# A change to a kernel

A Trainium2 kernel in Tile. Each change is traced through the code before it is run; then its result is given, and at the end why.

## The inputs

From the reference program:

~~~python
D_MODEL = 2048
BATCH = 1
SEQ = 512
DEPTH = 1
N_META = 16
CHUNK = 64
BLOCK = 128
PAD = BLOCK - N_META
CONV_W = 4
EPS = 1e-6
NEG = -1e30
DN_HEADS = 6
DN_DK = 128
DN_DV = 128
GLA_HEADS = 5
GLA_DK = 64
GLA_DV = 128
GLA_RANK = 16
GLA_NORMALIZER = 16.0
FOX_HEADS = 5
FOX_D = 128
DN_W = DN_HEADS * DN_DV
DN_KW = DN_HEADS * DN_DK
GLA_KW = GLA_HEADS * GLA_DK
GLA_W = GLA_HEADS * GLA_DV
FOX_W = FOX_HEADS * FOX_D
MIX_W = DN_W + GLA_W + FOX_W
DN_CONV_CH = 2 * DN_KW + DN_W
COL_SIZES = (DN_KW, DN_KW, DN_W, DN_W, DN_HEADS, DN_HEADS,
             GLA_KW, GLA_KW, GLA_W, GLA_W, GLA_RANK,
             FOX_W, FOX_W, FOX_W, FOX_W, FOX_HEADS)
IN_COLS = sum(COL_SIZES)
kernel_name = 'hymba_style_deltanet_gla_fox_hybrid'
_drawn_inputs = setup_inputs
def setup_inputs(seed: int = 0) -> dict:
    key = jax.random.key(seed)
    ks = jax.random.split(key, 16)
    f32 = jnp.float32
    x = jax.random.normal(ks[0], (BATCH, SEQ, D_MODEL), f32)
    meta_tokens = jax.random.normal(ks[1], (N_META, D_MODEL), f32)
    norm_w = 1.0 + 0.02 * jax.random.normal(ks[2], (DEPTH, D_MODEL), f32)
    w_in = jax.random.normal(ks[3], (DEPTH, D_MODEL, IN_COLS), f32) * D_MODEL ** -0.5
    conv_w = jax.random.normal(ks[4], (DEPTH, CONV_W, DN_CONV_CH), f32) * CONV_W ** -0.5
    a_log = jnp.log(jax.random.uniform(ks[5], (DEPTH, DN_HEADS), f32, 1.0, 16.0))
    dt = jnp.exp(jax.random.uniform(ks[6], (DEPTH, DN_HEADS), f32, math.log(1e-3), math.log(1e-1)))
    dt_bias = dt + jnp.log(-jnp.expm1(-dt))
    dn_norm_w = 1.0 + 0.02 * jax.random.normal(ks[7], (DEPTH, DN_DV), f32)
    w_gk2 = jax.random.normal(ks[8], (DEPTH, GLA_RANK, GLA_KW), f32) * GLA_RANK ** -0.5
    b_gk = 0.1 * jax.random.normal(ks[9], (DEPTH, GLA_KW), f32)
    gla_norm_w = 1.0 + 0.02 * jax.random.normal(ks[10], (DEPTH, GLA_DV), f32)
    b_f = 2.0 + 0.5 * jax.random.normal(ks[11], (DEPTH, FOX_HEADS), f32)
    w_out = jax.random.normal(ks[12], (DEPTH, MIX_W, D_MODEL), f32) * (MIX_W ** -0.5) * (2 * DEPTH) ** -0.5
    final_norm_w = 1.0 + 0.02 * jax.random.normal(ks[13], (D_MODEL,), f32)
    return {'x': x, 'meta_tokens': meta_tokens, 'norm_w': norm_w, 'w_in': w_in, 'conv_w': conv_w,
            'a_log': a_log, 'dt_bias': dt_bias, 'dn_norm_w': dn_norm_w, 'w_gk2': w_gk2,
            'b_gk': b_gk, 'gla_norm_w': gla_norm_w, 'b_f': b_f, 'w_out': w_out,
            'final_norm_w': final_norm_w}
def setup_inputs(seed=0):
    import zlib
    import numpy as np
    out = dict(_drawn_inputs(seed))
    spreads = {}
    factors = {'norm_w': 4.449,
     'a_log': 4.117,
     'dn_norm_w': 8.0,
     'b_gk': 5.891,
     'gla_norm_w': 8.0,
     'b_f': 4.113,
     'final_norm_w': 2.774}
    for name, (base, spread) in spreads.items():
        noise = np.random.default_rng([zlib.crc32(name.encode()), seed]).standard_normal(out[name].shape)
        drawn = base * np.exp(spread * noise) if base else spread * noise
        out[name] = jnp.asarray(drawn.astype(out[name].dtype))
    for name, factor in factors.items():
        out[name] = (out[name] * factor).astype(out[name].dtype)
    return out
~~~

## The kernel

This version passes the check below. Parts that the changes do not touch are left out, as marked.

~~~python
from contextlib import ExitStack
import concourse.bass as bass
import concourse.tile as tile
from concourse import mybir
from concourse._compat import with_exitstack
from concourse.masks import make_identity
F32 = mybir.dt.float32
F32R = mybir.dt.float32r
I32 = mybir.dt.int32
U8 = mybir.dt.uint8
BF16 = mybir.dt.bfloat16
AF = mybir.ActivationFunctionType
ALU = mybir.AluOpType
PSUM = bass.MemoryType.PSUM
DRAM = bass.MemoryType.DRAM
P = 128
D = 2048
KT = D // P
NM = 16
S = 512
T = NM + S
HT = T // 2
NB = S // P
EPS = 1e-6
H = 3
NN = NB * H
# ... lines 27 to 45 stand in the diff
        for what, start in (("dk", 768), ("dv", 1536), ("dq", 0)):
            for h in range(H * g, H * g + H):
                add((what, h), run(start + P * h, P))
# ... lines 49 to 68 stand in the diff
    pool = lambda n, b, **kw: ctx.enter_context(tc.tile_pool(name=n, bufs=b, **kw))
    cst = pool("cst", 1)
    hp = pool("hp", 2 * KT)
    wp = pool("wp", 2)
    zp = pool("zp", 11)
    six = pool("six", 8)
    wk = pool("wk", 2)
# ... lines 76 to 85 stand in the diff
        if name in dbg:
            nc.sync.dma_start(out=dbg[name], in_=ap)
    ident = cst.tile([P, P], F32, name="ident")
    make_identity(nc, ident)
    ones = t15("ones", (P, P))
    G.memset(ones, 1.0)
    eps_c = cst.tile([P, 1], F32, name="eps_c")
    G.memset(eps_c, EPS)
    cpk = cst.tile([P, 419], F32, name="cpk")
    nwc, cwc = cpk[:, 0:16], cpk[:, 16:88].rearrange("p (b w) -> p b w", w=4)
    mcc, dnw, glw, bgk, wgk = cpk[:, 88:94], cpk[:, 94:95], cpk[:, 95:96], cpk[:, 96:99], cpk[:, 99:419]
    nc.scalar.dma_start(out=cpk[:, 0:16], in_=consts[:, 0:16])
    gsc = cst.tile([P, T], BF16, name="gsc")
    G.memset(gsc, 1.0)
    G.memset(gsc[:, 0:1], 0.0)
    G.memset(gsc[:, NM:].rearrange("p (b t) -> p b t", b=NB)[:, :, 0:1], 0.0)
# ... lines 102 to 108 stand in the diff
        V.tensor_scalar_mul(dnws, dnw, float(P) ** -0.5)
    def load_half(src, name):
        raw = wp.tile([P, 1024], F32, tag="raw", name=f"raw{name}")
        nc.sync.dma_start(out=raw, in_=src)
        hi = wp.tile([P, 1024], F32R, tag="hi", name=f"whi{name}")
        lo = wp.tile([P, 1024], F32R, tag="lo", name=f"wlo{name}")
        split(raw, hi, lo)
        return hi, lo
    def split(raw, hi, lo):
        with tc.high_priority(offset=1000000):
# ... lines 119 to 157 stand in the diff
        for j in range(2):
            k = 2 * c + j
            if c == 0:
                nc.sync.dma_start(out=t[:, j], in_=xT[:, k])
                if j == 0:
                    wq.append(first_quarter(0, 0))
            elif j == 0:
                nc.sync.dma_start(out=t, in_=xT[:, k : k + 2, :])
            xh.append(part(f"xh{k}", T))
            xl.append(part(f"xl{k}", T))
            A.activation(xh[k], t[:, j], AF.Copy, scale=nwc[:, k : k + 1])
            V.scalar_tensor_tensor(out=xl[k], in0=t[:, j], scalar=nwc[:, k : k + 1],
                                   in1=xh[k].bitcast(F32), op0=ALU.mult, op1=ALU.subtract)
# ... lines 171 to 190 stand in the diff
            G.tensor_tensor(out=xs[c], in0=xs[c], in1=xs[c], op=ALU.mult)
        else:
            A.activation(xs[c], xs[c], AF.Square)
# ... lines 194 to 206 stand in the diff
            if scale is None:
                V.tensor_tensor(out=o, in0=p_[rows], in1=rstd[rows, t0 : t0 + n], op=ALU.mult)
            else:
                V.scalar_tensor_tensor(out=o, in0=p_[rows], scalar=scale, in1=rstd[rows, t0 : t0 + n],
                                       op0=ALU.mult, op1=ALU.mult)
    def silu(dst, src, name):
        n = src.shape[-1]
        t = row(f"st{name}")[:, :T]
        t = t[:, :n]
        G.tensor_scalar_max(t, src, LOW)
        A.activation(t, t, AF.Exp, scale=-1.0)
# ... lines 218 to 227 stand in the diff
    gd = drp.tile([17, T], F32, name="gd")
    gcol = cst.tile([P, 5, 17], F32, name="gcol")
    def gates():
        esc = cst.tile([P, 1], F32, name="esc")
        A.activation(esc[gr], mcc[gr, 2:3], AF.Exp)
        V.tensor_scalar(gt[gr], misc[gr], mcc[gr, 0:1], mcc[gr, 1:2], ALU.add, ALU.mult)
        V.scalar_tensor_tensor(out=ga[gr], in0=gt[gr], scalar=-1.0, in1=gt[gr], op0=ALU.mult, op1=ALU.min)
        A.activation(ga[gr], ga[gr], AF.Exp)
        A.activation(ga[gr], ga[gr], AF.Ln, bias=1.0)
        V.scalar_tensor_tensor(out=gt[gr], in0=gt[gr], scalar=0.0, in1=ga[gr], op0=ALU.min, op1=ALU.subtract)
        V.tensor_scalar(gt[gr], gt[gr], esc[gr], mcc[gr, 3:4], ALU.mult, ALU.max)
        V.tensor_scalar(scm[gr], gsc[gr], mcc[gr, 4:5], mcc[gr, 5:6], ALU.mult, ALU.add)
        V.tensor_tensor_scan(ga[gr], scm[gr], gt[gr], 0.0, ALU.mult, ALU.add)
        nc.scalar.dma_start(out=gd, in_=ga[gr])
        pt = psm.tile([P, 512], F32, tag="m", name="ptg")
        for b in range(NB):
            PE.transpose(pt[:, b * 17 : b * 17 + 17], ga[gr, NM + b * P : NM + (b + 1) * P], ident[gr, gr])
        PE.transpose(pt[:NM, 4 * 17 : 5 * 17], ga[gr, 0:NM], ident[gr, gr])
        V.tensor_copy(gcol[:, 0:4, :], pt[:, : 4 * 17].rearrange("p (b r) -> p b r", b=4))
# ... lines 247 to 262 stand in the diff
        p_, t0, n = parts[0]
        z = row(f"z{kind}{h}")[:, :T]
        V.tensor_tensor(out=z[:, :S], in0=p_, in1=rstd[:, t0 : t0 + n], op=ALU.mult)
        if t is None:
            t = zp.tile([P, S], F32, tag="zs", name=f"zs{kind}{h}")
        silu(t, z[:, :S], f"{kind}{h}")
        zs[kind, h] = t
    def bsl(b):
        return slice(NM + b * P, NM + (b + 1) * P)
    def dn_keys(g):
        st = {}
        hs = range(H * g, H * g + H)
        kT = six.tile([P, H, T], F32, tag="six", name=f"kT{g}")
        for j, h in enumerate(hs):
            conv_silu(("dk", h), 6 + h, kT[:, j])
        gb = six.tile([P, H, T], F32, tag="six", name=f"gb{g}")
        nc.scalar.dma_start(out=gb, in_=gd[6 + H * g : 6 + H * g + H, :].partition_broadcast(P))
        kd = six.tile([P, NN, P], F32, tag="six", name=f"kd{g}")
        at = six.tile([P, NN, P], F32, tag="six", name=f"at{g}")
        an = six.tile([P, NN, P], F32, tag="six", name=f"an{g}")
        sk = wk.tile([P, 5, H], F32, tag="sk", name=f"sk{g}")
        kdm = t15(f"kdm{g}", (NM, H, P))
        anm = wk.tile([NM, H, NM], F32, tag="anm", bufs=1, name=f"anm{g}")
        atm = wk.tile([NM, H, NM], F32, tag="atm", bufs=1, name=f"atm{g}")
        cols = wk.tile([P, 4, 5, H], F32, tag="cols", name=f"cols{g}")
# ... lines 288 to 290 left out
        for b in (4, 0, 1, 2, 3):
# ... lines 292 to 303 left out
            for j in range(H):
                dst = kd[:, b * H + j, :] if b < 4 else kdm[:, j, :]
# ... lines 306 to 309 left out
        A.activation(tmp, sk, AF.Ln, bias=eps_c)
        A.activation(br, tmp, AF.Exp, scale=-0.5)
# ... lines 312 to 322 left out
        for b in (4, 0, 1, 2, 3):
            r = NM if b == 4 else P
            ts = slice(0, NM) if b == 4 else bsl(b)
            pg = psm.tile([P, 512], F32, tag="m", name=f"pg{g}{b}")
# ... lines 327 to 331 left out
            for j in range(H):
                dst = an[:, b * H + j, :] if b < 4 else anm[:, j, :]
                V.scalar_tensor_tensor(out=dst, in0=pg[:r, j * r : (j + 1) * r], scalar=nb2[:r, b, j : j + 1],
                                       in1=e2[:r, j, :r], op0=ALU.mult, op1=ALU.mult)
        st.update(kT=kT, kd=kd, at=at, an=an, kdm=kdm, anm=anm, br=br, nbg=nbg)
        return st
    def dn_inverse(g, st):
        an, anm = st["an"], st["anm"]
        ab = six.tile([NN * 4 + H, 1024], F32, tag="six", name=f"ab{g}")
# ... lines 341 to 360 left out
        G.affine_select(out=a3, in_=a3, pattern=[[1, 32], [-1, 32]], base=0, channel_multiplier=0,
                        compare_op=ALU.is_gt, fill=0.0)
        G.affine_select(out=a3, in_=a3, pattern=[[1, 32], [-1, 32]], base=0, channel_multiplier=0,
                        compare_op=ALU.not_equal, fill=1.0)
        sc2 = drp.tile([NN * 4 + H, 1024], F32, tag="sc2", name=f"sc2{g}", bufs=2)
        nc.scalar.dma_start(out=sc2, in_=ab)
        iv = six.tile([P, 4, NN, 32], F32, tag="six", name=f"iv{g}")
# ... lines 368 to 388 left out
        uf = six.tile([P, NN, P], F32, tag="six", name=f"uf{g}")
# ... lines 390 to 395 left out
        for q in range(2):
# ... lines 397 to 407 left out
            A.copy(m2, pn)
            pu = psm.tile([64, 6, 64], F32, tag="m", name=f"pu{g}{q}")
            for n in ns:
                PE.matmul(pu[:, n - q * 6, :], b64[:, n - q * 6, :], m2[:, n - q * 6, :], start=True, stop=True)
            V.tensor_copy(uf[0:64, q * 6 : q * 6 + 6, 64:128], pu)
        st.update(um=um, uf=uf)
    def dn_values(g, st):
        vp = six.tile([P, NN, P], F32, tag="six", name=f"vp{g}")
        vpm = t15(f"vpm{g}", (NM, H, P))
        br = st["br"]
        for j in range(H):
            h = H * g + j
            v = row(f"v{h}")[:, :T]
            conv_silu(("dv", h), 12 + h, v)
            pv = psm.tile([P, 512], F32, tag="m", name=f"pv{h}")
            for b in range(NB):
                PE.transpose(pv[:, b * P : (b + 1) * P], v[:, bsl(b)], ident)
            for b in range(NB):
                V.tensor_scalar_mul(vp[:, b * H + j, :], pv[:, b * P : (b + 1) * P], br[:, b, j : j + 1])
            pv2 = psm.tile([P, 512], F32, tag="m", name=f"pvm{h}")
            PE.transpose(pv2[:NM, :P], v[:, 0:NM], ident)
            V.tensor_scalar_mul(vpm[:, j, :], pv2[:NM, :P], br[:NM, 4, j : j + 1])
        st.update(vp=vp, vpm=vpm)
# ... lines 431 to 437 stand in the diff
        br, nbg = st["br"], st["nbg"]
        py = psm.tile([P, 512], F32, tag="m", name=f"pym{g}")
        for j in range(H):
            PE.matmul(py[:NM, j * P : (j + 1) * P], st["um"][:NM, j, :NM], st["vpm"][:, j, :], start=True, stop=True)
        ym = t15(f"ym{g}")
        A.copy(ym[:NM], py[:NM, : H * P].rearrange("p (h d) -> p h d", h=H))
        p0 = psm.tile([P, 512], F32, tag="m", name=f"ps0{g}")
        for j in range(H):
            PE.matmul(p0[:, j * P : (j + 1) * P], st["kdm"][:, j, :], ym[:NM, j, :], start=True, stop=True)
        sst = t15(f"s0{g}")
        A.copy(sst, p0[:, : H * P].rearrange("p (h d) -> p h d", h=H))
        sq_ = wk.tile([P, NB, H], F32, tag="sqq", name=f"sqq{g}")
        so_ = wk.tile([P, NB, H], F32, tag="soo", name=f"soo{g}")
        f_ = wk.tile([P, 2, NB, H], F32, tag="ff", name=f"ff{g}")
        for b in range(NB):
            ts = bsl(b)
            p1 = psm.tile([P, 512], F32, tag="m", name=f"pa{g}{b}")
            p2 = psm.tile([P, 512], F32, tag="m", name=f"pq{g}{b}")
            for j in range(H):
                PE.matmul(p1[:, j * P : (j + 1) * P], kT[:, j, ts], qT[:, j, ts], start=True, stop=True)
            for j in range(H):
                PE.transpose(p2[:, j * P : (j + 1) * P], qT[:, j, ts], ident)
                sq = wk.tile([P, P], BF16, tag="sq", name=f"sqq{g}{b}{j}")
# ... lines 461 to 489 left out
            po = psm.tile([P, 512], F32, tag="m", name=f"po{g}{b}")
# ... lines 491 to 505 left out
            for j in range(H):
                A.activation(on[:, j, :], po[:, j * P : (j + 1) * P], AF.Copy, scale=f1[:, j : j + 1])
            pt = psm.tile([P, 512], F32, tag="m", name=f"pt{g}{b}")
            for j in range(H):
                PE.transpose(pt[:, j * P : (j + 1) * P], on[:, j, :], ident)
            for j in range(H):
                o = zs["dz", H * g + j][:, b * P : (b + 1) * P]
                V.scalar_tensor_tensor(out=o, in0=pt[:, j * P : (j + 1) * P], scalar=dnws[:, 0:1], in1=o,
                                       op0=ALU.mult, op1=ALU.mult)
            if b < NB - 1:
                sst = sn
    def tok_values(parts, name, t512, t16):
        v = row(f"v{name}")[:, :T]
        evac(parts, v)
        pv = psm.tile([P, 512], F32, tag="m", name=f"pv{name}")
        for b in range(NB):
            PE.transpose(pv[:, b * P : (b + 1) * P], v[:, bsl(b)], ident)
        A.copy(t512, pv[:, :512])
        pw = psm.tile([P, 512], F32, tag="m", name=f"pw{name}")
        PE.transpose(pw[:NM, :P], v[:, 0:NM], ident)
        A.copy(t16, pw[:NM, :P])
    kts, qts, ats = [], [], []
    def gla_pair(p):
        R = P if p < 2 else 64
# ... lines 530 to 540 stand in the diff
            tok_values(inproj(("gv", 2 * p + e)), f"g{2 * p + e}", vt[:, e], vm[:, e])
        u = row(f"gu{p}")[:, :T][:R]
# ... lines 543 to 549 stand in the diff
        A.activation(t, t, AF.Exp)
        A.activation(t, t, AF.Ln, bias=1.0)
        V.scalar_tensor_tensor(out=u, in0=u, scalar=0.0, in1=t, op0=ALU.min, op1=ALU.subtract)
        V.tensor_tensor_scan(gc, gsc[:R], u, 0.0, ALU.mult, ALU.add)
        SC = 1.0 / 16.0
        k4, q4, g4 = (a[:, NM:].rearrange("p (b t) -> p b t", b=NB) for a in (kT, qT, gc))
        n_n = ne * NB
        a32 = wk.tile([P, 8, 32], F32, tag="a32", bufs=1, name=f"a32{p}")
        G.memset(a32, 0.0)
        at = ats[0]
        def scores(s, li):
            npair = S // (2 * s)
            kx, qx = kts[li % 2][:R], qts[li % 2][:R]
            v4 = lambda t_: t_.rearrange("p (n h s) -> p n h s", h=2, s=s)
            gv, kv, qv = v4(gc[:, NM:]), v4(kT[:, NM:]), v4(qT[:, NM:])
            kxv, qxv = v4(kx), v4(qx)
            if s == 0:
                return
            d = wk.tile([P, S], F32, tag="gd", name=f"gdd{p}{li}")[:R]
            dv = v4(d)
            ref = gv[:, :, 0, s - 1 : s].to_broadcast([R, npair, s])
            V.tensor_tensor(out=dv[:, :, 1, :], in0=gv[:, :, 1, :], in1=ref, op=ALU.subtract)
            if s > 1:
                V.tensor_tensor(out=dv[:, :, 0, :], in0=ref, in1=gv[:, :, 0, :], op=ALU.subtract)
                A.activation(d, d, AF.Exp, scale=SC)
                V.tensor_tensor(out=kxv[:, :, 0, :], in0=kv[:, :, 0, :], in1=dv[:, :, 0, :], op=ALU.mult)
            else:
                A.activation(dv[:, :, 1, :], dv[:, :, 1, :], AF.Exp, scale=SC)
                kx = kT[:, NM:]
            V.tensor_tensor(out=qxv[:, :, 1, :], in0=qv[:, :, 1, :], in1=dv[:, :, 1, :], op=ALU.mult)
# ... lines 580 to 604 stand in the diff
                    for q in range(2):
                        sl = slice(64 * q, 64 * q + 32)
                        V.tensor_copy(at[sl, en, 64 * q + 32 : 64 * q + 64],
                                      ps[sl, : NB * 32].rearrange("p (n c) -> p n c", c=32))
                else:
                    m = lmk[:, li - 2, :].unsqueeze(1).to_broadcast([P, NB, 32])
                    V.copy_predicated(a32[:, en], m, ps[:, : NB * 32].rearrange("p (n c) -> p n c", c=32))
        for r in range(4):
            sl = slice(32 * r, 32 * r + 32)
            A.copy(at[sl, :n_n, sl], a32[sl, :n_n])
        dd = row(f"gkd{p}")[:, :S][:R]
        d4 = dd.rearrange("p (b t) -> p b t", b=NB)
        V.tensor_tensor(out=d4, in0=g4[:, :, P - 1 : P].to_broadcast([R, NB, P]), in1=g4, op=ALU.subtract)
        A.activation(dd, dd, AF.Exp, scale=SC)
        G.tensor_tensor(out=d4, in0=d4, in1=k4, op=ALU.mult)
        kdt = row(f"kdt{p}")[:, :S].rearrange("p (b d) -> p b d", b=NB)
        pk = psm.tile([P, 512], F32, tag="m", name=f"pkd{p}")
        for b in range(NB):
            PE.transpose(pk[:, b * P : b * P + R], dd[:, b * P : (b + 1) * P], ident[:R, :R])
        A.copy(kdt[:, :, :R], pk.rearrange("p (b d) -> p b d", b=NB)[:, :, :R])
        dm = wk.tile([P, NM], F32, tag="gdm", name=f"gdm{p}")[:R]
        V.tensor_tensor(out=dm, in0=gc[:, NM - 1 : NM].to_broadcast([R, NM]), in1=gc[:, :NM], op=ALU.subtract)
        A.activation(dm, dm, AF.Exp, scale=SC)
        V.tensor_tensor(out=dm, in0=dm, in1=kT[:, :NM], op=ALU.mult)
# ... lines 629 to 634 left out
        G.tensor_tensor(out=qd, in0=qd, in1=qT[:, NM:], op=ALU.mult)
# ... lines 636 to 638 left out
        for e in range(ne):
            rr = slice(64 * e, 64 * e + 64)
# ... lines 641 to 644 left out
        for b in range(NB - 1):
            pn = psm.tile([P, 512], F32, tag="m", name=f"pgn{p}{b}")
            for e in range(ne):
                rr = slice(64 * e, 64 * e + 64)
                PE.matmul(pn[rr, :P], kdt[:, b, rr], vt[:, e, b * P : (b + 1) * P], start=True, stop=True)
            sn = wk.tile([P, P], F32, tag="gst", bufs=5, name=f"gsn{p}{b}")[:R]
            V.scalar_tensor_tensor(out=sn, in0=ss[-1], scalar=eg[:, b : b + 1], in1=pn[:R, :P],
                                   op0=ALU.mult, op1=ALU.add)
            ss.append(sn)
        po = [psm.tile([P, 512], F32, tag="m", name=f"pgo{p}{e}") for e in range(ne)]
        for e in range(ne):
            rr = slice(64 * e, 64 * e + 64)
            for b in range(NB):
                bs = slice(b * P, (b + 1) * P)
                PE.matmul(po[e][:, bs], at[:, e * NB + b, :], vt[:, e, bs], start=True, stop=False)
                PE.matmul(po[e][:, bs], qd[rr, bs], ss[b][rr, :], start=False, stop=True)
        for e in range(ne):
            f = wk.tile([P, NB], F32, tag="gso", name=f"gso{p}{e}")
            for b in range(NB):
                sq = wk.tile([P, P], BF16, tag="sq", name=f"gsq{p}{b}{e}")
                A.activation(sq, po[e][:, b * P : (b + 1) * P], AF.Square, accum_out=f[:, b : b + 1])
            A.activation(f, f, AF.Ln, scale=1.0 / P, bias=eps_c)
            A.activation(f, f, AF.Exp, scale=-0.5)
            on = qk[:, e, :S]
            for b in range(NB):
                A.activation(on[:, b * P : (b + 1) * P], po[e][:, b * P : (b + 1) * P], AF.Copy, scale=f[:, b : b + 1])
            pt = psm.tile([P, 512], F32, tag="m", name=f"pgt{p}{e}")
            for b in range(NB):
                PE.transpose(pt[:, b * P : (b + 1) * P], on[:, b * P : (b + 1) * P], ident)
            o = zs["gz", 2 * p + e]
# ... lines 675 to 693 stand in the diff
            pa = psm.tile([P, 512], F32, tag="m", name=f"pfa{h}{b}")
            pd = psm.tile([P, 512], F32, tag="m", name=f"pfd{h}{b}")
            PE.matmul(pa[:, :m], qT[:, ts], kT[:, :m], start=True, stop=True)
            PE.matmul(pd[:, :P], qT[:, ts], kT[:, ts], start=True, stop=True)
            pr = row(f"fp{h}{b}")[:, :T]
            sm = wk.tile([P, 4], F32, tag="fsm", name=f"fsm{h}{b}")
            V.tensor_tensor_reduce(out=pr[:, :m], in0=pa[:, :m], in1=cb[:, :m], scale=1.0, scalar=-3e38,
                                   op0=ALU.subtract, op1=ALU.max, accum_out=sm[:, 0:1])
            V.tensor_tensor_reduce(out=pr[:, m : m + P], in0=pd[:, :P], in1=cm[:, b], scale=1.0, scalar=sm[:, 0:1],
                                   op0=ALU.subtract, op1=ALU.max, accum_out=sm[:, 1:2])
# ... lines 704 to 724 stand in the diff
        st = dn_keys(g)
        dn_values(g, st)
        dn_queries(g, st)
        dn_inverse(g, st)
        dn_mix(g, st)
    for h in range(GLA_HEADS):
        gate_z("gz", h)
    for h in range(DN_HEADS):
        dump(f"odn{h}", zs["dz", h])
    kq = [six.tile([P, 3 * S], F32, tag="six", name=f"kq{i}") for i in range(2)]
    for t in kq:
        G.memset(t, 0.0)
    kts += [kq[0][:, :S], kq[0][:, S : 2 * S]]
    qts += [kq[0][:, 2 * S :], kq[1][:, :S]]
    ats.append(kq[1][:, S:].rearrange("p (n t) -> p n t", t=P))
    for p in range(3):
        gla_pair(p)
    for h in range(GLA_HEADS):
        dump(f"ogl{h}", zs["gz", h])
    for h in range(FOX_HEADS):
        fox_head(h)
    for h in range(FOX_HEADS):
        dump(f"ofx{h}", zs["fz", h])
# ... lines 748 to 750 left out
    def split_o(i):
        z = zs[heads[i]]
        hi, lo = part(f"oh{i}"), part(f"ol{i}")
        A.copy(hi, z)
        V.tensor_tensor(out=lo, in0=z, in1=hi.bitcast(F32), op=ALU.subtract)
# ... lines 756 to 764 left out
    def load_last(c):
        raw = wp.tile([P, 1024], F32, tag="raw", name=f"rawl{c}")
        nc.sync.dma_start(out=raw, in_=w_out[c, LAST // 2])
        r = []
        for j in range(2):
            hi, lo = part(f"wlh{c}{j}"), part(f"wll{c}{j}")
# ... lines 771 to 775 left out
    for cc in range(4):
# ... lines 777 to 788 left out
                a = zp.tile([P, S], F32, tag="zs", name=f"acc{cc}{tb}")
            else:
                a = six.tile([P, S], F32, tag="six", name=f"acc{cc}{tb}")
# ... lines 792 to 805 left out
    rr = wk.tile([P, 4], F32, tag="frs", bufs=1, name="frs")
    for tb in range(4):
        for cc in (3, 0, 1, 2):
            a = acc[tb, cc]
            cuts = 2 if (tb, cc) == (3, 2) else 1
            for n in range(cuts):
                c = slice(512 // cuts * n, 512 // cuts * (n + 1))
                p_ = pa[tb] if cc == 3 else psm.tile([P, 512], F32, tag="m", name=f"pz{tb}{cc}{n}")
                for j in range(2):
                    hi, lo = wl[cc][j]
# ... lines 816 to 818 left out
                A.activation(sq[:, c], a[:, c], AF.Square, accum_out=ss[:, tb, cc + 2 * n : cc + 2 * n + 1])
            if cc != 2:
                G.tensor_tensor(out=a, in0=a, in1=fw[cc], op=ALU.mult)
        r = rr[:, tb : tb + 1]
        V.reduce_sum(r, ss[:, tb, : 3 + cuts], axis=mybir.AxisListType.X)
        A.activation(r, r, AF.Ln, scale=1.0 / D, bias=eps_c)
        A.activation(r, r, AF.Exp, scale=-0.5)
        for cc in (3, 0, 1, 2):
            a = acc[tb, cc]
            if cc == 0:
                A.activation(a, a, AF.Copy, scale=r)
            elif cc == 2:
                V.scalar_tensor_tensor(out=a, in0=a, scalar=r, in1=fw[cc], op0=ALU.mult, op1=ALU.mult)
            else:
                V.tensor_scalar_mul(a, a, r)
            q = nc.scalar if cc % 2 else nc.sync
            q.dma_start(out=out[tb * P : (tb + 1) * P, cc * 512 : (cc + 1) * 512], in_=a)
def _layout(x, meta_tokens, norm_w, w_in, conv_w, a_log, dt_bias, dn_norm_w, w_gk2, b_gk,
            gla_norm_w, b_f, w_out, final_norm_w):
    import numpy as np
    c = np.ascontiguousarray
    f = np.float32
# ... lines 841 to 850 stand in the diff
                            np.concatenate([one6, -one6, one5]),
                            np.concatenate([z6, np.asarray(a_log)[0], z5]),
                            np.concatenate([-3e38 * one6, -110.0 * one6, -3e38 * one5]),
                            np.concatenate([z6, one6, z5]), np.concatenate([z6, z6, one5])], 1)
    j, i = np.arange(P)[:, None] % 32, np.arange(32)[None, :]
# ... lines 856 to 862 stand in the diff
        misc, np.asarray(dn_norm_w)[0][:, None], np.asarray(gla_norm_w)[0][:, None],
# ... lines 864 to 870 stand in the diff
def kernel(**inputs):
    import concourse.bacc as bacc
    from concourse.bass_utils import run_bass_kernel_spmd
    arrays = _layout(**inputs)
    nc = bacc.Bacc("TRN2", target_bir_lowering=False, num_devices=1)
    args = {n: nc.dram_tensor(f"in_{n}", a.shape, mybir.dt.from_np(a.dtype), kind="ExternalInput").ap()
            for n, a in arrays.items()}
    out = nc.dram_tensor("out_0", (S, D), F32, kind="ExternalOutput").ap()
    with tile.TileContext(nc, schedule_with_timeline_sim=True) as tc:
        tile_hybrid_trunk(tc, *args.values(), out)
    r = run_bass_kernel_spmd(nc, [{f"in_{n}": a for n, a in arrays.items()}], core_ids=[0])
    return r.results[0]["out_0"].reshape(1, S, D)
~~~

## The check

Each version is built for the chip and then run in the instruction-level simulator with its race detector on. The run must end, and the outputs must be finite and agree with the reference within bounds. A version can fail by a data race, a semaphore race, a deadlock, NaN or inf, wrong values, a read of memory that it has not written, or a refusal by the build. The simulator fills memory that was never written with NaN and refuses most reads of bytes that still belong to an earlier tile. Tile gives a tile its slot at its first write; tiles of one tag take their slots in the order in which the code first writes them, while other ready work may be reordered; a deadlock over slots is found when the kernel is built. The race detector takes semaphore waits and drains, with what follows from them, as order. Queue order serves between TensorE's matmuls and transposes, except in the row-tile case below; on another engine it does not order a compute instruction's write after an earlier compute instruction's read, whatever the distance. It also counts as data races, when nothing orders them, two engines on one PSUM bank and 32-partition quadrant, reads included; two matmuls from different row tiles of one tiling mode into one bank and quadrant; and two Pool instructions in which different Q7 cores both read or both write the same 16 partitions, the cores being counted from each operand's start partition. A wait on an engine's compute instruction covers its earlier compute instructions. Most reads of SBUF or PSUM bytes last written under another tensor's name are refused, padding included.

## Change 1, to the kernel above

~~~diff
--- before.py
+++ after.py
@@ -27,19 +27,17 @@
 BIG = 1e30
 LOW = -87.0
 DN_HEADS, GLA_HEADS, FOX_HEADS = 6, 5, 5
-R0 = 96
+R0 = 32
 R1 = R0 + 17
-Q4 = 3084 + 256
 def _cols():
     def run(start, n):
         return list(range(start, start + n))
     none = lambda n: [-1] * n
-    blocks = [run(Q4, 64) + run(5004, 16) + none(16)
-              + run(3072, 6) + run(3078, 6) + run(7580, 5) + none(15)]
-    name = {"misc": 0}
+    gates = run(5004, 16) + none(16) + run(3072, 6) + run(3078, 6) + run(7580, 5) + none(15)
+    blocks, name = [], {}
     def add(key, cols):
         name[key] = len(blocks)
-        blocks.append(cols + none(P - len(cols)))
+        blocks.append(cols)
     for g in range(2):
         for h in range(H * g, H * g + H):
             add(("dz", h), run(2304 + P * h, P))
@@ -49,20 +47,21 @@
     for h in range(GLA_HEADS):
         add(("gz", h), run(4364 + P * h, P))
     for p in range(3):
-        n = P if p < 2 else 64
-        add(("gk", p), run(3404 + P * p, n))
         if p < 2:
+            add(("gk", p), run(3404 + P * p, P))
             add(("gq", p), run(3084 + P * p, P))
+        else:
+            add(("gk", p), run(3404 + P * p, 64) + run(3084 + P * p, 64))
         for h in range(2 * p, min(2 * p + 2, GLA_HEADS)):
             add(("gv", h), run(3724 + P * h, P))
     for h in range(FOX_HEADS):
         for what, start in (("fk", 5660), ("fv", 6300), ("fq", 5020), ("fz", 6940)):
             add((what, h), run(start + P * h, P))
-    return [c for b in blocks for c in b], name
-COLS, BLOCK_OF = _cols()
+    return gates, [c for b in blocks for c in b], name
+GATE_COLS, COLS, BLOCK_OF = _cols()
 NBLK = len(COLS) // P
 @with_exitstack
-def tile_hybrid_trunk(ctx, tc, xT, xtok, w_in, w_out, consts, lmask, fin_w, out, dbg=None):
+def tile_hybrid_trunk(ctx, tc, xT, xtok, w_gate, w_in, w_out, consts, lmask, fin_w, out, dbg=None):
     nc = tc.nc
     ctx.enter_context(nc.allow_low_precision("operands are split exactly into two parts"))
     dbg = dbg or {}
@@ -76,10 +75,10 @@
     psb = pool("psb", 4, space=PSUM)
     psm = pool("psm", 4, space=PSUM)
     drp = pool("drp", 1, space=DRAM)
-    def row(name, shape=(P, 3 + T)):
-        return wk.tile(list(shape), F32, tag="row", bufs=7, name=name)
-    def t15(name, shape=(P, H, P)):
-        return wk.tile(list(shape), F32, tag="t15", bufs=7, name=name)
+    def row(name, dt=F32):
+        return wk.tile([P, 3 + T], dt, tag="row", bufs=7, name=name)
+    def t15(name, shape=(P, H, P), dt=F32):
+        return wk.tile(list(shape), dt, tag="t15", bufs=6, name=name)
     V, A, G, PE = nc.vector, nc.scalar, nc.gpsimd, nc.tensor
     A.preload_act_table_set("natural_log_exp_and_others")
     def dump(name, ap):
@@ -102,7 +101,7 @@
     lmk = cst.tile([P, 6, 32], U8, name="lmk")
     dnws = cst.tile([P, 1], F32, name="dnws")
     def more_constants():
-        lm32 = wk.tile([P, 6, 32], I32, tag="t15", bufs=7, name="lm32")
+        lm32 = wk.tile([P, 6, 32], I32, tag="t15", bufs=6, name="lm32")
         nc.sync.dma_start(out=cpk[:, 16:], in_=consts[:, 16:])
         nc.sync.dma_start(out=lm32, in_=lmask)
         V.tensor_copy(lmk, lm32)
@@ -119,39 +118,41 @@
             A.copy(hi, raw)
             V.tensor_tensor(out=lo, in0=raw, in1=hi.bitcast(F32), op=ALU.subtract)
     def load_rows(src, name):
-        raw = row(f"raw{name}")[:, :512]
+        n = src.shape[-1]
+        raw = row(f"raw{name}")[:, :n]
         nc.sync.dma_start(out=raw, in_=src)
-        hi, lo = (zp.tile([P, 512], F32R, tag="zs", name=f"w{n}{name}") for n in ("hi", "lo"))
+        hi, lo = (zp.tile([P, 512], F32R, tag="zs", name=f"w{i}{name}")[:, :n] for i in ("hi", "lo"))
         split(raw, hi, lo)
         return hi, lo
     def part(name, n=512):
         return hp.tile([P, T], F32R, tag="x", name=name)[:, :n]
     xh, xl = [], []
     rstd = cst.tile([P, T], F32, name="rstd")
-    def inproj_part(ps, parts, k0, n, hi, lo):
+    def inproj_part(ps, parts, k0, n, hi, lo, m=P):
         for j in range(n):
             k = k0 + j
             for wt, xx in ((hi, xh), (hi, xl), (lo, xh)):
                 for p_, (t0, nt) in zip(ps, parts):
-                    PE.matmul(p_[:, :nt], wt[:, j * P : (j + 1) * P], xx[k][:, t0 : t0 + nt],
+                    PE.matmul(p_[:, :nt], wt[:, j * m : (j + 1) * m], xx[k][:, t0 : t0 + nt],
                               start=(k == 0 and wt is hi and xx is xh),
                               stop=(k == KT - 1 and wt is lo))
-    def inproj_begin(key, meta=True):
+    def inproj_begin(key, meta=True, first=0):
         b = BLOCK_OF[key]
-        parts = [(0, HT), (HT, HT)] if meta else [(NM, S)]
+        n = (T - first) // 2
+        parts = [(first, n), (first + n, n)] if meta else [(NM, S)]
         ps = [psb.tile([P, 512], F32, tag="b", name=f"pp{b}_{i}") for i in range(len(parts))]
         return b, ps, parts
     done = {}
-    def inproj(key, meta=True):
+    def inproj(key, meta=True, first=0):
         if key not in done:
-            b, ps, parts = inproj_begin(key, meta)
+            b, ps, parts = inproj_begin(key, meta, first)
             for half in range(2):
                 inproj_part(ps, parts, 8 * half, 8, *load_half(w_in[b, half], f"{b}_{half}"))
             done[key] = [(p_[:, :n], t0, n) for p_, (t0, n) in zip(ps, parts)]
         return done.pop(key)
     xs = []
-    def first_quarter(b, q):
-        return load_rows(w_in[b, q // 2][:, (q % 2) * 512 : (q % 2 + 1) * 512], f"{b}q{q}")
+    def first_quarter(i, q):
+        return load_rows(w_in[i, q // 2][:, (q % 2) * 512 : (q % 2 + 1) * 512], f"{i}q{q}")
     def load_x(c):
         t = six.tile([P, 2, T], F32, tag="six", name=f"xs{c}")
         xs.append(t)
@@ -171,20 +172,19 @@
     pw = psm.tile([P, 512], F32, tag="m", name="warm")
     for i in range(10):
         PE.matmul(pw[:, :P], ones, ones, start=True, stop=True)
-    FIRST = ("misc", ("dz", 0))
-    begun = [inproj_begin(key, meta) for key, meta in zip(FIRST, (True, False))]
+    begun = [inproj_begin(("dz", h), False)[1:] for h in range(2)]
     for q in range(4):
         wq = []
-        for i, (b, ps, parts) in enumerate(begun):
+        for i in range(2):
             if q + i > 0:
-                wq.append(first_quarter(b, q))
+                wq.append(first_quarter(i, q))
             load_x(2 * q + i)
-        for (b, ps, parts), w in zip(begun, wq):
-            inproj_part(ps, parts, 4 * q, 4, *w)
+        for i in range(2):
+            inproj_part(*begun[i], 4 * q, 4, *wq[i])
         if q == 1:
             more_constants()
-    for key, (b, ps, parts) in zip(FIRST, begun):
-        done[key] = [(p_[:, :n], t0, n) for p_, (t0, n) in zip(ps, parts)]
+    for h in range(2):
+        done["dz", h] = [(p_[:, :n], t0, n) for p_, (t0, n) in zip(*begun[h])]
     for c in range(KT // 2):
         e = G if c < 5 else V
         if c < 5:
@@ -194,13 +194,16 @@
         if c not in (0, 5):
             e.tensor_tensor(out=xs[5 * (c > 5)], in0=xs[5 * (c > 5)], in1=xs[c], op=ALU.add)
     V.tensor_tensor(out=xs[0], in0=xs[0], in1=xs[5], op=ALU.add)
+    V.tensor_tensor(out=xs[0][:, 0], in0=xs[0][:, 0], in1=xs[0][:, 1], op=ALU.add)
     for a in range(2):
         pr = psm.tile([P, 512], F32, tag="m", name=f"pr{a}")
         hs_ = slice(a * HT, (a + 1) * HT)
-        for j in range(2):
-            PE.matmul(pr[:, :HT], ones, xs[0][:, j, hs_], start=(j == 0), stop=(j == 1))
+        PE.matmul(pr[:, :HT], ones, xs[0][:, 0, hs_], start=True, stop=True)
         A.activation(rstd[:, hs_], pr[:, :HT], AF.Ln, scale=1.0 / D, bias=eps_c)
         A.activation(rstd[:, hs_], rstd[:, hs_], AF.Exp, scale=-0.5)
+    pgate = [psb.tile([P, 512], F32, tag="b", name=f"pgate{a}")[:64] for a in range(2)]
+    gparts = [(0, HT), (HT, HT)]
+    inproj_part(pgate, gparts, 0, KT, *load_half(w_gate, "gate"), m=64)
     def evac(parts, dst, off=0, rows=slice(0, P), scale=None):
         for p_, t0, n in parts:
             o = dst[rows, off + t0 : off + t0 + n]
@@ -218,10 +221,8 @@
         A.activation(t, t, AF.Ln, bias=1.0)
         A.activation(t, t, AF.Exp, scale=-1.0)
         V.tensor_tensor(out=dst, in0=src, in1=t, op=ALU.mult)
-    misc = cst.tile([P, T], F32, name="misc")
-    mp = inproj("misc")
-    evac(mp, misc, rows=slice(0, 64), scale=0.125)
-    evac(mp, misc, rows=slice(64, P))
+    misc = cst.tile([64, T], F32, name="misc")
+    evac([(p_[:, :n], t0, n) for p_, (t0, n) in zip(pgate, gparts)], misc, rows=slice(0, 64))
     gr = slice(R0, R1)
     gw = six.tile([P, 3, T], F32, tag="six", name="gw")
     scm, gt, ga = gw[:, 0], gw[:, 1], gw[:, 2]
@@ -247,16 +248,18 @@
         V.tensor_copy(gcol[:NM, 4, :], pt[:NM, 4 * 17 : 5 * 17])
     gates()
     dump("gcol", gcol[:, 0:4])
-    def conv_silu(key, blk, dst):
+    def conv_silu(key, blk, dst, meta=True):
+        t0 = 0 if meta else NM
         pb = row(f"pb{blk}")
-        G.memset(pb[:, 0:3], 0.0)
-        evac(inproj(key), pb, off=3)
-        c = row(f"cv{blk}")[:, :T]
-        V.tensor_scalar_mul(c, pb[:, 0:T], cwc[:, blk, 0:1])
+        if meta:
+            G.memset(pb[:, 0:3], 0.0)
+        evac(inproj(key, first=0 if meta else NM - 4), pb, off=3)
+        c = row(f"cv{blk}")[:, t0:T]
+        V.tensor_scalar_mul(c, pb[:, t0:T], cwc[:, blk, 0:1])
         for w in range(1, 4):
-            V.scalar_tensor_tensor(out=c, in0=pb[:, w : w + T], scalar=cwc[:, blk, w : w + 1], in1=c,
+            V.scalar_tensor_tensor(out=c, in0=pb[:, t0 + w : w + T], scalar=cwc[:, blk, w : w + 1], in1=c,
                                    op0=ALU.mult, op1=ALU.add)
-        silu(dst, c, f"c{blk}")
+        silu(dst[:, t0:], c, f"c{blk}")
     zs = {}
     def gate_z(kind, h, t=None):
         parts = inproj((kind, h), meta=False)
@@ -431,7 +434,7 @@
     def dn_queries(g, st):
         qT = six.tile([P, H, T], F32, tag="six", name=f"qT{g}")
         for j in range(H):
-            conv_silu(("dq", H * g + j), H * g + j, qT[:, j])
+            conv_silu(("dq", H * g + j), H * g + j, qT[:, j], meta=False)
         st["qT"] = qT
     def dn_mix(g, st):
         kT, kd, at, uf, qT, vp = (st[k] for k in ("kT", "kd", "at", "uf", "qT", "vp"))
@@ -530,11 +533,13 @@
         ne = 2 if p < 2 else 1
         qk = six.tile([P, 3, T], F32, tag="six", name=f"gqk{p}")
         kT, qT, gc = qk[:R, 0], qk[:R, 1], qk[:R, 2]
-        evac(inproj(("gk", p)), qk[:, 0], rows=slice(0, R))
+        kparts = inproj(("gk", p))
+        evac(kparts, qk[:, 0], rows=slice(0, R))
         if p < 2:
-            evac(inproj(("gq", p), meta=False), qk[:, 1], rows=slice(0, R), scale=0.125)
+            evac(inproj(("gq", p), meta=False), qk[:, 1], scale=0.125)
         else:
-            qT = misc[:64]
+            evac(kparts, qk[:, 1], rows=slice(64, P), scale=0.125)
+            nc.scalar.dma_start(out=qT, in_=qk[64:, 1])
         vt = six.tile([P, 2, S], F32, tag="six", name=f"gvt{p}")
         vm = t15(f"gvm{p}", (NM, 2, P))
         for e in range(ne):
@@ -543,7 +548,7 @@
         t = row(f"gt{p}")[:, :T][:R]
         for a in range(2):
             pg = psm.tile([P, 512], F32, tag="m", name=f"pgk{p}{a}")
-            PE.matmul(pg[:R, :HT], wgk[64:80, P * p : P * p + R], misc[64:80, a * HT : (a + 1) * HT],
+            PE.matmul(pg[:R, :HT], wgk[:16, P * p : P * p + R], misc[:16, a * HT : (a + 1) * HT],
                       start=True, stop=True)
             V.tensor_scalar_add(u[:, a * HT : (a + 1) * HT], pg[:R, :HT], bgk[:R, p : p + 1])
         V.scalar_tensor_tensor(out=t, in0=u, scalar=-1.0, in1=u, op0=ALU.mult, op1=ALU.min)
@@ -580,25 +585,18 @@
             return kx, qx
         for li, s in enumerate((64, 32, 16, 8, 4, 2, 1, 0)):
             kx, qx = scores(s, li) if s else (kT[:, NM:], qT[:, NM:])
-            for e in range(ne):
-                ps = psm.tile([P, 512], F32, tag="m", name=f"pss{p}{li}{e}")
-                rr = slice(64 * e, 64 * e + 64)
-                en = slice(NB * e, NB * e + NB)
-                for b in range(NB):
-                    t0 = b * P
-                    if s == 64:
-                        PE.matmul(ps[0:64, b * 64 : b * 64 + 64], kx[rr, t0 : t0 + 64], qx[rr, t0 + 64 : t0 + 128],
+            pss = [psm.tile([P, 512], F32, tag="m", name=f"pss{p}{li}{e}") for e in range(ne)]
+            heads2 = [(e, pss[e], slice(64 * e, 64 * e + 64), slice(NB * e, NB * e + NB)) for e in range(ne)]
+            n = s if s > 16 else 32
+            for b in range(NB):
+                for r in range(P // (2 * n) if s > 16 else 4):
+                    k0 = b * P + r * (2 * n if s > 16 else n)
+                    q0 = k0 + n if s > 16 else k0
+                    o0 = 2 * n * r if s > 16 else n * r
+                    for e, ps, rr, en in heads2:
+                        PE.matmul(ps[o0 : o0 + n, b * n : b * n + n], kx[rr, k0 : k0 + n], qx[rr, q0 : q0 + n],
                                   start=True, stop=True)
-                    elif s == 32:
-                        for q in range(2):
-                            PE.matmul(ps[64 * q : 64 * q + 32, b * 32 : b * 32 + 32],
-                                      kx[rr, t0 + 64 * q : t0 + 64 * q + 32],
-                                      qx[rr, t0 + 64 * q + 32 : t0 + 64 * q + 64], start=True, stop=True)
-                    else:
-                        for r in range(4):
-                            PE.matmul(ps[32 * r : 32 * r + 32, b * 32 : b * 32 + 32],
-                                      kx[rr, t0 + 32 * r : t0 + 32 * r + 32],
-                                      qx[rr, t0 + 32 * r : t0 + 32 * r + 32], start=True, stop=True)
+            for e, ps, rr, en in heads2:
                 if s == 64:
                     V.tensor_copy(at[0:64, en, 64:128], ps[0:64, : NB * 64].rearrange("p (n c) -> p n c", c=64))
                 elif s == 32:
@@ -675,19 +673,40 @@
             V.scalar_tensor_tensor(out=o, in0=pt, scalar=glw[:, 0:1], in1=o, op0=ALU.mult, op1=ALU.mult)
     def fox_head(h):
         qk = six.tile([P, 3, T], F32, tag="six", name=f"fqk{h}")
-        kT, vt, qT = qk[:, 0], qk[:, 1, :S], qk[:, 2]
+        kT, qT = qk[:, 0], qk[:, 2]
         evac(inproj(("fk", h)), kT)
-        vm = t15(f"fvm{h}", (NM, P))
-        tok_values(inproj(("fv", h)), f"f{h}", vt, vm)
+        v = row(f"vf{h}")[:, :T]
+        evac(inproj(("fv", h)), v)
+        pv = psm.tile([P, 512], F32, tag="m", name=f"pvf{h}")
+        for b in range(NB):
+            PE.transpose(pv[:, b * P : (b + 1) * P], v[:, bsl(b)], ident)
+        vhi, vlo = (row(f"v{n}{h}", dt=F32R)[:, :S] for n in ("hi", "lo"))
+        v3 = t15(f"v3{h}", (P, P))
+        A.copy(vhi, pv)
+        V.tensor_tensor(out=vlo, in0=pv, in1=vhi.bitcast(F32), op=ALU.subtract)
+        A.copy(v3, pv[:, 3 * P :])
+        v4 = t15(f"v4{h}", (P, NB, 32))
+        G.tensor_copy(v4, v[:, 0:32].unsqueeze(1).to_broadcast([P, NB, 32]))
+        pw = psm.tile([P, 512], F32, tag="m", name=f"pwf{h}")
+        PE.transpose(pw[:, :P], v4.rearrange("p b t -> p (b t)"), ident)
+        vm = t15(f"fvm{h}", (P, 2, P), F32R)
+        A.copy(vm[:, 0], pw[:, :P])
+        V.tensor_tensor(out=vm[:, 1], in0=pw[:, :P], in1=vm[:, 0].bitcast(F32), op=ALU.subtract)
         evac(inproj(("fq", h), meta=False), qT, scale=float(P) ** -0.5)
         cc = six.tile([P, 2 * T + S], F32, tag="six", name=f"fc{h}")
-        gate_z("fz", h, cc[:, T + S : T + 2 * S])
+        z = wk.tile([P, S], F32, tag="gd", name=f"fz{h}") if h < 2 else cc[:, T + S : T + 2 * S]
+        gate_z("fz", h, z)
         cb, cm = cc[:, :T], cc[:, T : T + S].rearrange("p (b t) -> p b t", b=NB)
         nc.scalar.dma_start(out=cb, in_=gd[12 + h, :].partition_broadcast(P))
         G.affine_select(out=cm, in_=cb[:, NM:].rearrange("p (b t) -> p b t", b=NB), pattern=[[0, NB], [-1, P]],
                         base=0, channel_multiplier=1, compare_op=ALU.is_ge, fill=BIG)
-        ptm = row(f"ptm{h}", (NM, S))
-        po = psm.tile([P, 512], F32, tag="m", name=f"pfo{h}")
+        mt = t15(f"fmt{h}", (P, NB, 32))
+        G.memset(mt, 0.0)
+        mhi, mlo = (row(f"ptm{n}{h}", dt=F32R)[:, :S] for n in ("hi", "lo"))
+        for t in (mhi, mlo):
+            G.memset(t, 0.0)
+        hi, lo = (six.tile([P, 3, T], F32R, tag="six", name=f"fp{n}{h}") for n in ("hi", "lo"))
+        p3 = t15(f"fp3{h}", (P, P))
         for b in range(NB):
             m = NM + b * P
             ts = bsl(b)
@@ -704,21 +723,32 @@
             V.tensor_scalar_mul(sm[:, 2:3], sm[:, 1:2], -1.0)
             A.activation(pr[:, : m + P], pr[:, : m + P], AF.Exp, bias=sm[:, 2:3], accum_out=sm[:, 3:4])
             V.reciprocal(sm[:, 0:1], sm[:, 3:4])
-            V.tensor_scalar_mul(pr[:, : m + P], pr[:, : m + P], sm[:, 0:1])
+            V.tensor_scalar_mul(mt[:, b, :NM], pr[:, :NM], sm[:, 0:1])
+            V.tensor_scalar_mul(pr[:, NM : m + P], pr[:, NM : m + P], sm[:, 0:1])
             px = psm.tile([P, 512], F32, tag="m", name=f"pfx{h}{b}")
             for jb in range(b + 1):
                 PE.transpose(px[:, jb * P : (jb + 1) * P], pr[:, NM + jb * P : NM + (jb + 1) * P], ident)
-            pt = row(f"fpt{h}{b}")[:, :S]
-            A.copy(pt[:, : (b + 1) * P], px[:, : (b + 1) * P])
-            pw = psm.tile([P, 512], F32, tag="m", name=f"pfw{h}{b}")
-            PE.transpose(pw[:NM, :P], pr[:, :NM], ident)
-            A.copy(ptm[:, b * P : (b + 1) * P], pw[:NM, :P])
-            ob = po[:, b * P : (b + 1) * P]
-            PE.matmul(ob, vm, ptm[:, b * P : (b + 1) * P], start=True, stop=False)
-            for jb in range(b + 1):
-                PE.matmul(ob, vt[:, jb * P : (jb + 1) * P], pt[:, jb * P : (jb + 1) * P], start=False, stop=(jb == b))
-        o = zs["fz", h]
-        V.tensor_tensor(out=o, in0=po[:, :512], in1=o, op=ALU.mult)
+            n = min(b + 1, 3)
+            x, bs = px[:, : n * P].rearrange("p (j t) -> p j t", j=n), slice(b * P, (b + 1) * P)
+            A.copy(hi[:, :n, bs], x)
+            V.tensor_tensor(out=lo[:, :n, bs], in0=x, in1=hi[:, :n, bs].bitcast(F32), op=ALU.subtract)
+            if b == 3:
+                A.copy(p3, px[:, 3 * P :])
+        pw = psm.tile([P, 512], F32, tag="m", name=f"pfw{h}")
+        PE.transpose(pw[:, :P], mt.rearrange("p b t -> p (b t)"), ident)
+        for b in range(NB):
+            r, bs = slice(32 * b, 32 * b + 32), slice(b * P, (b + 1) * P)
+            A.copy(mhi[r, bs], pw[r, :P])
+            V.tensor_tensor(out=mlo[r, bs], in0=pw[r, :P], in1=mhi[r, bs].bitcast(F32), op=ALU.subtract)
+        po = psm.tile([P, 512], F32, tag="m", name=f"pfo{h}")
+        for jb in range(3):
+            js, qs = slice(jb * P, (jb + 1) * P), slice(jb * P, S)
+            for i, (v_, p_) in enumerate(((vhi, hi), (vhi, lo), (vlo, hi))):
+                PE.matmul(po[:, qs], v_[:, js], p_[:, jb, qs], start=(jb + i == 0), stop=False)
+        PE.matmul(po[:, 3 * P :], v3, p3, start=False, stop=False)
+        for v_, p_ in ((0, mhi), (0, mlo), (1, mhi)):
+            PE.matmul(po, vm[:, v_], p_, start=False, stop=v_ == 1)
+        V.tensor_tensor(out=z, in0=po[:, :512], in1=z, op=ALU.mult)
     for g in range(2):
         for h in range(H * g, H * g + H):
             gate_z("dz", h)
@@ -841,10 +871,10 @@
     x, w_in, w_out = (np.asarray(a) for a in (x, w_in, w_out))
     xt = np.concatenate([np.asarray(meta_tokens), x[0]], 0).T.reshape(KT, P, T)
     wz = np.concatenate([w_in[0], np.zeros((D, 1), f)], 1)
+    wg = wz[:, np.asarray(GATE_COLS)].reshape(KT, P, 64).transpose(1, 0, 2).reshape(P, 1024)
     wz = wz[:, np.asarray(COLS)].reshape(2, 8, P, NBLK, P)
     wo = w_out[0].reshape(KT // 2, 2, P, 4, 512)
     z6, z5 = np.zeros(6, f), np.zeros(5, f)
-    one6, one5 = np.ones(6, f), np.ones(5, f)
     one6, one5 = np.ones(6, f), np.ones(5, f)
     misc = np.zeros((P, 6), f)
     misc[R0:R1] = np.stack([np.concatenate([z6, np.asarray(dt_bias)[0], np.asarray(b_f)[0]]),
@@ -856,7 +886,7 @@
     lm = np.stack([(j // (2 * s) == i // (2 * s)) & (j // s % 2 == 0) & (i // s % 2 == 1)
                    for s in (16, 8, 4, 2, 1)] + [j == i], 1).astype(np.int32)
     gk = np.zeros((P, 320), f)
-    gk[64:80] = np.asarray(w_gk2)[0]
+    gk[:16] = np.asarray(w_gk2)[0]
     consts = np.concatenate([
         np.asarray(norm_w)[0].reshape(KT, P).T,
         np.asarray(conv_w)[0].reshape(4, 18, P).transpose(2, 1, 0).reshape(P, 72),
@@ -864,7 +894,7 @@
         np.concatenate([np.asarray(b_gk)[0], np.zeros(64, f)]).reshape(3, P).T, gk], 1)
     return {
         "xT": c(xt.transpose(1, 0, 2)), "xtok": c(x[0]),
-        "w_in": c(wz.transpose(3, 0, 2, 1, 4).reshape(NBLK, 2, P, 1024)),
+        "w_gate": c(wg), "w_in": c(wz.transpose(3, 0, 2, 1, 4).reshape(NBLK, 2, P, 1024)),
         "w_out": c(wo.transpose(3, 0, 2, 1, 4).reshape(4, KT // 2, P, 1024)),
         "consts": c(consts), "lmask": c(lm), "fin_w": c(np.asarray(final_norm_w)),
     }
~~~

### Trace

1. The hunks in order.
 - Header and `_cols`: `R0` goes 96→32; gate columns become a 64-wide list; `misc` leaves `blocks`; `("gk", 2)` holds 64 k and 64 q columns.
 - Signature: `w_gate` is added.
 - Pools: tag `t15` goes 7→6 slots; `row` and `t15` take a dtype.
 - `load_rows`, `inproj_part` (`m`), `inproj_begin`/`inproj` (`first`).
 - Start: dz0 and dz1 begin together instead of misc and dz0.
 - Sum of squares: the two halves are added on VectorE, then one matmul per half.
 - `pgate`: two tiles of tag `b`, 64 rows; `misc` is [64, T].
 - `conv_silu(meta=False)` for the DeltaNet queries.
 - `gla_pair`: q of pair 2 comes by DMA; `wgk` and `misc` move to rows 0:16; the score loops interleave heads.
 - `fox_head`: split F32R products, meta columns packed through `mt`/`v4`.
 - Host layout: `wg`, `gk[:16]`.

2. Column layout. `gates` is 16+16+6+6+5+15 = 64 entries. Rank rows land at 0..15 and gate rows at 32..48, which is `slice(R0, R1)` = 32:49. Every block is now added without padding: `("gk", 2)` is 64+64 = 128 and each other is `run(..., P)`. k of pair 2 starts at 3404+256 and q at 3084+256, both inside their fields. `wg` is built while `wz` is still [D, cols+1], so -1 picks the zero column. The argument order xT, xtok, w_gate, w_in matches the dict. The layout agrees.

3. Does `first_quarter(i, q)` fetch the right block? dz0 is added first and dz1 second, so the indices 0 and 1 are right. At q=0, i=0 `load_x(0)` appends `first_quarter(0, 0)`; then i=1 appends the other. At q=3 both are appended by the loop. `begun[i]` is `(ps, parts)` and matches `inproj_part(ps, parts, k0, n, hi, lo)`. k runs 0..15, start at k=0 and stop at k=15.

4. PSUM tag `b`, 4 slots: dz0 and dz1 take one each, `pgate` two. The two `pgate` tiles are evacuated into `misc` before any further `inproj`. The first later one, dz2, comes after dz0 and dz1 have been popped by `gate_z`. No wait cycle.

5. Gate matmul: `load_half(w_gate, "gate")` gives [P, 1024] = 16 tiles of 64; `j * m` with j=15 ends at 1024. Output `pgate[..][:64]`, 264 columns. `rstd` is written before the evacuation. `misc` rows 0:64 are all written, those without a column with zero. The old factor 0.125 on rows 0:64 served q and now stands in the evacuation of `qk[:, 1]`.

6. Gates at 32:49: `mcc`, `esc`, `gsc`, `scm`, `gt`, `ga` are all sliced by `gr`, one quadrant, so no VectorE instruction has SBUF inputs in different quadrants. The transposes use `ident[gr, gr]` on row tile 32, 17 rows ≤ 32, and every write into `ptg` comes from that row tile. `wgk[:16]` and `misc[:16]` share start 0.

7. Sum of squares: `xs[0][:, 0]` becomes the total of both halves; one matmul with `ones` replaces two. Output in place at identical addresses. Same value.

8. Queries without meta: `first` = 12, n = 258, parts (12, 258) and (270, 258), ending at 528. `evac` with off 3 writes `pb` columns 15..530. Reads: w=0 takes 16..527, w=3 takes 19..530. Nothing below 15 is read, so the missing memset does no harm. `qT[:, j, 0:16]` stays unwritten; the printed reads use `bsl(b)`, which starts at 16. Lines 461 to 489 are left out.

9. GLA pair 2: `kparts` is read twice, rows 0:64 and 64:128, same partitions for PSUM, `rstd` and output. The DMA carries `qk[64:, 1]` to `qk[:64, 1]`, disjoint rows of one tile; Tile orders it after the evacuation and before the readers. All 528 columns are written.

10. Scores. s=64: r=0, k0=bP, q0=k0+64, output rows 0:64. s=32: r=0,1, k0=bP+64r, q0=k0+32, output rows 64r. s≤16: r=0..3, k0=q0=bP+32r, output rows 32r. These are the old indices. Do adjacent matmuls from row tiles 0 and 64 meet in one bank? e=0 writes `pss[0]` and e=1 `pss[1]`, and two live tiles occupy separate banks, so the Trainium skill's row-tile rule on PSUM is kept. Two of four `m` slots are live, and both are read before the next level needs more than the spare two.

11. FoX sums. `hi[:, :n, bs]` with n = 1, 2, 3, 3 fills (jb, b) for jb ≤ b, jb ≤ 2. The reads `p_[:, jb, qs]` cover columns jb·128..511, all filled. Block 3 on 3 is `v3`, `p3`. The first matmul (jb=0, i=0) has start and writes all 512 columns, so as the Trainium skill's PSUM page states, later ones without it accumulate. Only lo·lo is dropped.

12. FoX meta: `v4` repeats tokens 0..31 four times, so `vm` row 32b+t is token t. `mt` is zeroed, then columns `[b, :16]` written; the transpose puts query block b's weights on rows 32b..32b+15, zeros on 16 more. `mhi[r, bs]` keeps only the rows of block b; the rest is from the memset. Tokens 16..31 meet zeros. Correct and finite.

13. Operands in that part: Pool reads only SBUF (`v`, `v4`, `mt`, `mhi`, `mlo`). VectorE subtractions have one PSUM input each. `G.memset` on F32R tiles is new; no printed line has it, and the Trainium skill does not say that it is refused. This stays an open point.

14. Slots. FoX `t15`: v3, v4, vm, mt, p3 = 5 of 6. `row`: vhi, vlo, mhi, mlo are held, and three remain for `pr`; v, z and the silu row free earlier. `six`: qk, cc, hi, lo = 4, plus held cc2 and cc3 at h=4 makes 6 of 8. The `gd` tag has two slots, taken for good by heads 0 and 1; printed GLA users come before. `cc` ends at 1552 ≤ 1568.

15. `t15` with 6 in the DeltaNet part: printed holders are kdm, vpm, ym, s0. kdm, vpm and ym end before the block loop, and what the omitted lines hold beside them cannot be counted. Space falls by one t15 slot, so no overflow arises from it.

16. Weighing: no certain fault was found. The riskiest new access is the packed meta read of `mhi`/`mlo`, closed by `G.memset(t, 0.0)` and the memset of `mt`. Remaining doubts are a slot deadlock on `t15` and a refusal of the F32R memset. The forecast is a pass.

Verdict before the run: it passes the check (chance of passing: 69 in 100).

### Result

The version was refused by the build.

~~~text
AssertionError: memset: ap has dtype dt.float32r, which MEMSET cannot write (the compiler back end fails NEFF generation with NCC_IXCG864, an ISA check); memset a float32 bitcast of the access pattern instead, ap.bitcast(dt.float32), which fills it with the constant's float32 bits (a float32r matmul truncates the low 12 mantissa bits of whatever the tile holds)
  line 910, in kernel: tile_hybrid_trunk(tc, *args.values(), out)
  line 775, in tile_hybrid_trunk: fox_head(h)
  line 707, in fox_head: G.memset(t, 0.0)
~~~

## Trying a fix

Step 13 left this point open: it names `G.memset` on F32R tiles as new. The message settles it: MEMSET cannot write dtype float32r, reached through `fox_head(h)` at `G.memset(t, 0.0)`. `mhi` and `mlo` are the tiles; the other memsets fill F32, BF16 tiles. A float32 bitcast supplies the same zero bits.

~~~diff
--- before.py
+++ after.py
@@ -705,5 +705,5 @@
         mhi, mlo = (row(f"ptm{n}{h}", dt=F32R)[:, :S] for n in ("hi", "lo"))
         for t in (mhi, mlo):
-            G.memset(t, 0.0)
+            G.memset(t.bitcast(F32), 0.0)
         hi, lo = (six.tile([P, 3, T], F32R, tag="six", name=f"fp{n}{h}") for n in ("hi", "lo"))
         p3 = t15(f"fp3{h}", (P, P))
~~~

The memset now sees float32 over the same bytes, and zero keeps its value when a float32r matmul truncates low bits. The bitcast adds no tile and no space. `bitcast(F32)` already serves on slices of such tiles, though in the printed code as an input. The build stopped in the first FoX head, so a slot deadlock on `t15` or `six`, or a refusal of a later mixed operand, may still be hidden; a pass is more likely than not. Chance of passing: 72 in 100.

The patched version passed the check.

The run confirms that the build accepts a memset of `mhi` and `mlo` through a float32 bitcast and that the outputs then agree; the patched version was not run on a chip. No slot deadlock and no later refusal was hidden behind the first one. The patch cures the fault: the same zeros are written on the same engine, nothing of the change is given up, and the printed code shows no second place to mend.

## Why change 1 failed

The rule comes from the message: a memset may not have a float32r output. Before change 1 these lines did not meet it. `ptm` was a float32 tile of `NM` rows without a memset, and `A.copy(ptm[:, b * P : (b + 1) * P], pw[:NM, :P])` filled it block by block. The packed layout leaves rows outside each `mhi[r, bs]` unwritten by the copies, so it needs a fill on F32R tiles.

On a chip. The build refuses this version, so no program exists and nothing reaches a chip.

The trace in hindsight. Step 13 stood at the fault. It wrote "`G.memset` on F32R tiles is new; no printed line has it", and then left it as "an open point". Nothing printed showed float32r to be a legal memset output. The printed F32R tiles outside the new fill are written by `A.copy`, `A.activation` and VectorE arithmetic. Those lines prove no refusal, but they left this operand without support.

Step 12 had already taken "the rest is from the memset" as settled. Step 16 then named the packed meta read as the riskiest access and closed it with `G.memset(t, 0.0)`, the very line the build refuses, while listing its refusal as a mere remaining doubt. Step 13 also lists `v4`, `mt`, `mhi` and `mlo` among what Pool reads. The printed Pool instructions on these tiles only write them, although the tiles are in SBUF as the step says.

The counts recheck: 64 gate columns, `pb` columns 15..530 written, `cc` ending at 1552 of 1568, and `six` at 6 of 8. The slot deadlock on `t15` that step 16 kept as a doubt did not appear in the patched version.

To carry over. When a change gives a tile helper a new dtype such as float32r, check each instruction that writes those tiles for whether it may output that dtype, the `memset` fills included, before counting on the bytes it supplies.
